# A change to a kernel

A Trainium2 kernel in Tile. Each change is traced through the code before it is run; then its result is given, and at the end why.

## The inputs

From the reference program:

~~~python
D_MODEL = 1024
BATCH = 1
SEQ = 1024
DEPTH = 1
D_MIX = 2 * D_MODEL
D_POOL = D_MIX // 2
D_MLSTM = D_MIX - D_POOL
POOL_WINDOWS = (2, 4, 8, 16)
N_POOL_GROUPS = len(POOL_WINDOWS)
POOL_GROUP_DIM = D_POOL // N_POOL_GROUPS
N_HEADS = 4
HEAD_DIM = D_MLSTM // N_HEADS
QKV_BLOCK = 4
N_QKV_BLOCKS = D_MLSTM // QKV_BLOCK
CONV_WIDTH = 5
CHUNK = 128
N_DIRS = 2
EPS = 1e-6
NEG_INF = -1e30
D_MIX_2 = D_MODEL
HEAD_DIM_2 = 64
W_A = D_MIX_2 // 4
W_B = D_MIX_2 // 4
W_C = D_MIX_2 - W_A - W_B
N_HEADS_A = W_A // HEAD_DIM_2
N_Q_HEADS = W_C // HEAD_DIM_2
GQA_GROUP = 4
N_KV_HEADS = N_Q_HEADS // GQA_GROUP
KV_W = N_KV_HEADS * HEAD_DIM_2
CONV_WIDTH_2 = 31
CONV_PAD = CONV_WIDTH_2 // 2
WINDOW = 128
BLOCK = 128
N_BUCKETS = 32
MAX_DISTANCE = 128
LN_EPS = 1e-5
NEG_INF_2 = -1e30
DEEPNORM_ALPHA = (2 * DEPTH) ** 0.25
DEEPNORM_BETA = (8 * DEPTH) ** -0.25
SPLITS = (W_A, W_A, W_A,
          W_B, W_B, W_B,
          W_C, KV_W, KV_W, W_C)
_drawn_inputs = setup_inputs
def setup_inputs(seed=0):
    out = dict(first_inputs(seed))
    for name, value in second_inputs(seed + 1).items():
        if name != "x":
            out[name + "_2"] = value
    return out
def setup_inputs(seed=0):
    import zlib
    import numpy as np
    out = dict(_drawn_inputs(seed))
    spreads = {}
    factors = {'conv_b': 3.953,
     'ln_in_b_2': 2.77,
     'gmlp_ln_g_2': 8.0,
     'gmlp_ln_b_2': 53.043,
     'b_spatial_2': 6.273,
     'conv_b_2': 8.0,
     'conv_ln_g_2': 8.0,
     'conv_ln_b_2': 39.963,
     'attn_sink_2': 64.0,
     'rel_bias_2': 5.475,
     'post_ln_b_2': 2.737}
    for name, (base, spread) in spreads.items():
        noise = np.random.default_rng([zlib.crc32(name.encode()), seed]).standard_normal(out[name].shape)
        drawn = base * np.exp(spread * noise) if base else spread * noise
        out[name] = __import__('jax').numpy.asarray(drawn.astype(out[name].dtype))
    for name, factor in factors.items():
        out[name] = (out[name] * factor).astype(out[name].dtype)
    return out
~~~

## The kernel

This version passes the check below. Parts that the changes do not touch are left out, as marked.

~~~python
import math
from contextlib import ExitStack, contextmanager
import numpy as np
import concourse.bass as bass
import concourse.tile as tile
from concourse import mybir
F32 = mybir.dt.float32
F32R = mybir.dt.float32r
BF16 = mybir.dt.bfloat16
AF = mybir.ActivationFunctionType
ALU = mybir.AluOpType
DRAM = bass.MemoryType.DRAM
PSUM = bass.MemoryType.PSUM
P = 128
S = 1024
NJ = S // P
D = 1024
KD = D // P
NH = 4
HD = 256
WINDOWS = (2, 4, 8, 16)
QB = 3
ET = mybir.EngineType
EPS = 1e-6
LN_EPS = 1e-5
BIG = 1e30
ALPHA = 2.0 ** 0.25
GELU_C = math.sqrt(2.0 / math.pi)
V_GIN, V_PSC, V_CB, V_MHW, V_SKIP, V_CW = 0, 8, 16, 24, 32, 40
V_CW2, V_CB2, V_CLG, V_CLB, V_EDGE = 80, 142, 144, 146, 148
NV = 208
class Net:
    def __init__(self, tc, a, out, dbg=None):
        self.tc, self.nc, self.a, self.out, self.dbg = tc, tc.nc, a, out, dbg or {}
        self.uid = 0
        self.pb = {"b": 4, "pj": 4}
    def name(self, s):
        self.uid += 1
        return f"{s}_{self.uid}"
    def pool(self, stack, name, side="left", bufs=1):
        return stack.enter_context(
            self.tc.tile_pool(name=name, bufs=bufs, side=side, reuse_waits="tile")
        )
    def t(self, pool, shape, tag, dt=F32, bufs=None):
        return pool.tile(shape, dt, tag=tag, name=self.name(tag), bufs=bufs)
    def bank(self, tag="b"):
        return self.ps.tile([P, 512], F32, tag=tag, name=self.name(tag), bufs=self.pb[tag])
    @contextmanager
    def in_order(self, *engines):
        bb = self.nc.cur_bb.bb
        n = len(bb.instructions)
        yield
        last = {}
        dep = mybir.DependencyInfo(mybir.DependencyClass.NoSync, mybir.DependencyReason.DATA)
        for i in bb.instructions[n:]:
            if i.engine in engines:
                if i.engine in last:
                    self.tc.add_manual_dep(i, last[i.engine], dep, reason="order")
                last[i.engine] = i.name
    def load(self, dst, src):
        self.nc.sync.dma_start(dst, src)
    def split(self, src, hi, lo, lo_eng):
        self.nc.scalar.activation(hi, src, AF.Copy)
        lo_eng.tensor_tensor(lo, src, hi.bitcast(F32), ALU.subtract)
    def mm(self, *args, **kw):
        self.nc.tensor.matmul(*args, **kw)
    def tr(self, out, in_, n=P):
        self.nc.tensor.transpose(out, in_, self.ident[:n, :n])
    def slot(self, dt=F32):
        return self.t(self.ws, [P, KD, P], "w", dt)
    def weight(self, src, lo_eng=None):
        raw = self.slot()
        self.load(raw[:], src)
        return self.split_weight(raw, lo_eng)
    def split_weight(self, raw, lo_eng=None):
        hi = self.slot(F32R)
        lo = self.slot(F32R)
        self.split(raw[:], hi[:], lo[:], lo_eng or self.nc.gpsimd)
        return hi, lo
    def half_t(self, b, wts, xhi, xlo, h):
        whi, wlo = wts
        sl = slice(h * 512, (h + 1) * 512)
        n = 0
        for w, x in ((whi, xhi), (whi, xlo), (wlo, xhi)):
            for k in range(KD):
                self.mm(b[:], w[:, k, :], x[:, k, sl], start=n == 0, stop=n == 3 * KD - 1)
                n += 1
    def proj_t(self, src, xhi, xlo, lo_eng=None):
        wts = self.weight(src, lo_eng)
        banks = [self.bank("pj"), self.bank("pj")]
        for h in range(2):
            self.half_t(banks[h], wts, xhi, xlo, h)
        return banks
    def proj_t2(self, srcs, xhi, xlo, between=None):
        wts = [self.weight(x) for x in srcs]
        banks = [[self.bank("pj"), self.bank("pj")] for _ in srcs]
        for h in range(2):
            for b, w in zip(banks, wts):
                self.half_t(b[h], w, xhi, xlo, h)
            if h == 0 and between:
                between()
        return banks
    def rsqrt(self, out, in_, n):
        self.nc.gpsimd.tensor_tensor(
            out, in_, self.mhalf[:, 0:1].to_broadcast([P, n]), ALU.pow
        )
    def setup(self, stack):
        nc, a = self.nc, self.a
        c = self.pool(stack, "const")
        self.ps = stack.enter_context(self.tc.tile_pool(name="ps", bufs=3, space=PSUM))
        self.dram = stack.enter_context(
            self.tc.tile_pool(name="dram", bufs=1, space=DRAM)
        )
        self.cst = self.t(c, [P, 3 * P], "cst")
        self.ident = self.cst[:, 0:P]
        self.mask = [self.cst[:, P : 2 * P], self.cst[:, 2 * P : 3 * P]]
        self.vec = self.t(c, [P, NV], "vec")
        self.mhalf = self.t(c, [P, 1], "mhalf")
        self.hvec = self.t(c, [P, V_EDGE], "hvec")
        d = self.dram
        self.d_h = d.tile([S, D], F32, name="d_h")
        self.d_x2 = d.tile([S, D], F32, name="d_x2")
        self.d_q = d.tile([KD, P, S], F32, name="d_q")
        self.d_qq = d.tile([4, 2, P, S], F32, name="d_qq")
        self.d_v = d.tile([NJ, P, D], F32, name="d_v")
        self.d_c = d.tile([NJ, P, D], F32, name="d_c")
        self.d_wz = d.tile([KD, P, S], F32, name="d_wz")
        self.d_sk = d.tile([KD, P, S], F32, name="d_sk")
        self.d_m = d.tile([2, NJ, NH, P], F32, name="d_m")
        self.d_w = d.tile([2, NJ, NH, P], F32, name="d_w")
        self.d_dc = d.tile([2, NH, NJ], F32, name="d_dc")
        self.d_bias = d.tile([8, P, 512], F32, name="d_bias")
    def consts(self):
        nc, a = self.nc, self.a
        nc.vector.memset(self.mhalf[:], -0.5)
        self.load(self.cst[:], a["consts"])
# ... lines 137 to 197 left out
    def zgate(self, banks, out):
        nc = self.nc
        for h in range(2):
            sl = slice(h * 512, h * 512 + 512)
            nc.scalar.activation(out[:, sl], banks[h][:], AF.Tanh, scale=0.5)
            nc.vector.scalar_tensor_tensor(
                out[:, sl], out[:, sl], 1.0, banks[h][:], ALU.add, ALU.mult
            )
    def pool_branch(self, uhi, ulo, yhi, ylo):
        nc, a = self.nc, self.a
        PADL = 8
        with ExitStack() as st:
            pu = self.pool(st, "poolu", side="right")
            def padded():
                u = self.t(pu, [P, S + 16], "u", bufs=2)
                nc.gpsimd.memset(u[:, 0:PADL], 0.0)
                nc.gpsimd.memset(u[:, PADL + S :], 0.0)
                return u
            def evac(u, h, bank):
                nc.scalar.activation(u[:, PADL + h * 512 : PADL + h * 512 + 512], bank[:], AF.Copy)
# ... lines 218 to 222 left out
            def pooled(g):
                if g == 3:
                    return first
                srcs = []
                for i in range(2):
                    banks = self.proj_t(a["w_in"][2 * g + i], uhi, ulo)
                    u = padded()
                    for h in range(2):
                        evac(u, h, banks[h])
                    srcs.append(u)
                return srcs
# ... lines 234 to 266 left out
            def zproj(g):
                zz = []
                for i in range(2):
                    banks = self.proj_t(a["w_in"][8 + 2 * g + i], uhi, ulo)
                    z = self.t(p, [P, S], "z", bufs=3)
                    self.zgate(banks, z)
                    zz.append(z)
                return zz
# ... lines 275 to 334 left out
    def mx_branch(self, uhi, ulo, cT, sts, gacc):
        nc, a = self.nc, self.a
        with ExitStack() as st:
# ... lines 338 to 341 left out
            def fold(i):
# ... lines 343 to 349 left out
                A = self.t(p, [P, P], "A", bufs=2)
# ... lines 351 to 452 left out
    def gates(self, gacc, gsm):
        nc, a = self.nc, self.a
        R = 36
        DR = (slice(0, 4), slice(32, 36))
# ... lines 457 to 460 left out
            def rows(tag):
                return self.t(p, [R, NJ, P], tag)
# ... lines 463 to 489 left out
            def flat(x, d):
                v = x[DR[d]].rearrange("r j t -> r (j t)")
                return v if d == 0 else v[:, ::-1]
# ... lines 493 to 546 left out
    def ln_head_out(self, p, hs, j):
        nc = self.nc
        st6 = self.t(p, [P, NH, 6], "st6", bufs=2)
        mv = self.t(p, [P, NH, 2], "mv", bufs=2)
        for h in range(NH):
            nc.vector.bn_stats(st6[:, h, :], hs[:, j, h * HD : (h + 1) * HD])
            nc.vector.bn_aggr(mv[:, h, :], st6[:, h, :])
        rs = self.t(p, [P, NH], "rs", bufs=2)
        ve = self.t(p, [P, NH], "ve", bufs=2)
        nc.vector.tensor_scalar(ve[:], mv[:, :, 1], EPS, None, ALU.add)
        self.rsqrt(rs[:], ve[:], NH)
        return mv, rs
    def ln_head_apply(self, p, hs, j, mv, rs):
        nc = self.nc
        nb = self.t(p, [P, NH], "nb", bufs=2)
        nc.vector.scalar_tensor_tensor(nb[:], mv[:, :, 0], -1.0, rs[:], ALU.mult, ALU.mult)
        for h in range(NH):
            sl = slice(h * HD, (h + 1) * HD)
            nc.scalar.activation(
                hs[:, j, sl], hs[:, j, sl], AF.Identity, bias=nb[:, h : h + 1], scale=rs[:, h : h + 1]
            )
    def ln_head_load(self, sts, free, j):
        tk = slice(j * P, (j + 1) * P)
        res = []
        for src in (self.d_wz, self.d_sk):
            if len(free) < 4:
                t = self.slot()
                parts = [t[:, 0:4, :], t[:, 4:8, :]]
            else:
                parts = [sts[:, free[q], :, :] for q in range(2)]
                free += free[:2]
                del free[:2]
            for q, x in enumerate(parts):
                self.load(x, src[4 * q : 4 * q + 4, :, tk].rearrange("k p t -> p k t"))
            res.append([x.rearrange("p k t -> p (k t)") for x in parts])
        return res
    def ln_head_t(self, hs, j, wz, sk):
        nc = self.nc
        for q in range(2):
            b = self.bank()
            for k in range(4):
                self.tr(b[:, k * P : (k + 1) * P], hs[:, j, (4 * q + k) * P : (4 * q + k + 1) * P])
            o = hs[:, j, q * 512 : (q + 1) * 512]
            nc.vector.tensor_tensor(o, b[:], wz[q], ALU.mult)
            nc.gpsimd.tensor_tensor(o, o, sk[q], ALU.add)
    def mlstm(self, hs, sts, om):
        nc = self.nc
        with ExitStack() as st:
            pb = self.pool(st, "mlsb", side="right")
            run = ExitStack()
            p = self.pool(run, "mls", side="right")
            pq = self.pool(run, "mlsq", side="right")
            self.background(om.early(pb))
            C = {}
            for d in range(2):
                for h in range(NH):
                    C[d, h] = self.t(pb, [P, 2, HD + 2], f"C{d}{h}")
            vts = [self.t(p, [P, NH, HD + 2], f"vt{q}") for q in range(2)]
            for v in vts:
                nc.gpsimd.memset(v[:, :, HD : HD + 1], 1.0)
                nc.gpsimd.memset(v[:, :, HD + 1 : HD + 2], -1.0)
            def fetch(step, d):
                j = step if d == 0 else NJ - 1 - step
                tk = slice(j * P, (j + 1) * P)
                mb = self.t(p, [P, NH, P], "mb", bufs=2)
# ... lines 612 to 628 left out
            def prep(step, d, mb, cn, qt, wb):
                j = step if d == 0 else NJ - 1 - step
                rc = d * 4
                late = step >= NJ // 2
                vt = vts[1 - d if late else d]
                if step != NJ // 2:
                    self.load(vt[:, :, 0:HD], self.d_v[j].rearrange("p (h e) -> p h e", h=NH))
# ... lines 636 to 645 left out
                if qt is not None:
                    q4 = qt[:].rearrange("p (h k) t -> p h k t", k=2)
                    for k in range(2):
                        nc.gpsimd.tensor_tensor(q4[:, :, k, :], q4[:, :, k, :], wb[:], ALU.mult)
                if cn is not None:
                    for h in range(NH):
# ... lines 652 to 656 left out
            def core(step, d, vt, pt, cn, qt, mid):
                j = step if d == 0 else NJ - 1 - step
                rc = d * 4
                for h in range(NH):
                    if h == 2 and mid:
                        mid()
                    b = self.bank("pj")
                    o = b[:, 0 : HD + 2]
                    self.mm(o, pt[:, h, :], vt[:, h, :], start=True, stop=step == 0)
                    if step > 0:
                        for k in range(2):
                            self.mm(o, qt[:, 2 * h + k, :], C[d, h][:, k, :], start=False, stop=k == 1)
                    den = self.t(p, [P, 1], "den", bufs=4)
                    nc.vector.tensor_scalar(
# ... lines 671 to 674 left out
                    if step < NJ // 2:
                        nc.scalar.activation(hsl, b[:, 0:HD], AF.Copy, scale=den[:])
                    else:
                        nc.vector.scalar_tensor_tensor(hsl, b[:, 0:HD], den[:], hsl, ALU.mult, ALU.add)
                    if step == NJ - 1:
                        continue
                    x = (d * NH + h) * NJ + j
                    for k in range(2):
                        sb = self.bank()
                        c0 = h * HD + k * P
                        self.mm(sb[:, 0 : HD + 2], cn[:, c0 : c0 + P], vt[:, h, :], start=True, stop=True)
                        if step == 0:
                            nc.scalar.activation(C[d, h][:, k, :], sb[:, 0 : HD + 2], AF.Copy)
                        else:
                            nc.vector.scalar_tensor_tensor(
                                C[d, h][:, k, :],
# ... lines 691 to 698 left out
            ahead = [fetch(*u) for u in units[:2]]
            nxt = prep(*units[0], *ahead.pop(0))
            fin, mid, free = None, None, []
            order = ExitStack()
            for i, u in enumerate(units):
                if i == 4:
                    order.enter_context(self.in_order(ET.SP, ET.Activation))
                cur = nxt
                if i + 1 < len(units):
                    nxt = prep(*units[i + 1], *ahead.pop(0))
                if i + 2 < len(units):
                    ahead.append(fetch(*units[i + 2]))
                buf = self.ln_head_load(sts, free, fin) if mid else None
                j = core(*u, *cur, mid)
                if i in (1, 3, 5, 7, 9, 10, 12, 13, 14):
                    self.tick(1)
                if i >= NJ and i % 2:
                    free += [NJ - 1 - u[0], u[0]]
                if i + 1 == len(units):
# ... lines 718 to 723 left out
                if u[0] >= NJ // 2:
                    fin = j
                    st = self.ln_head_out(pb, hs, j)
                    mid = lambda j=j, st=st: self.ln_head_apply(pb, hs, j, *st)
            buf = self.ln_head_load(sts, free, fin)
            self.tick(1)
# ... lines 730 to 732 left out
    def ln_stats(self, p, x):
        nc = self.nc
        st6 = self.t(p, [P, 2, 6], "ls6", bufs=2)
        mv = self.t(p, [P, 2], "lmv", bufs=2)
        for q in range(2):
            nc.vector.bn_stats(st6[:, q, :], x[:, q * 512 : (q + 1) * 512])
        nc.vector.bn_aggr(mv[:], st6[:].rearrange("p a b -> p (a b)"))
        return mv
    def ln_apply(self, x, mu, rs, g, b):
        nc = self.nc
        nc.vector.scalar_tensor_tensor(x, x, mu, g, ALU.subtract, ALU.mult)
        nc.vector.scalar_tensor_tensor(x, x, rs, b, ALU.mult, ALU.add)
    def bcast_row(self, pool, r, tag):
        t = self.t(pool, [P, D], tag)
        self.load(t[:], self.a["rows"][r : r + 1, :].to_broadcast([P, D]))
        return t
    def background(self, gen):
        self.bg = gen
    def tick(self, n=None):
        while self.bg is not None and (n is None or n > 0):
            try:
                next(self.bg)
            except StopIteration:
                self.bg = None
            if n is not None:
                n -= 1
    def conf_front(self, p, xhi, xlo, acc, first):
        nc, a = self.nc, self.a
        yps = []
        def conv():
            for i in range(2):
                cw = V_CW2 + 31 * i
                nc.vector.tensor_scalar(
                    acc[:, i, :], yps[i][:, 0:S], self.hvec[:, cw : cw + 1], self.vec[:, V_CB2 + i : V_CB2 + i + 1], ALU.mult, ALU.add
                )
                yield
                for k in range(1, 31):
                    nc.vector.scalar_tensor_tensor(
                        acc[:, i, :], yps[i][:, k : k + S], self.hvec[:, cw + k : cw + k + 1], acc[:, i, :], ALU.mult, ALU.add
                    )
                    yield
        for i in range(2):
            tb = self.t(p, [P, S], "tb", bufs=1)
            bb, ba = first if i == 0 else self.proj_t2([a["w_in_2"][13], a["w_in_2"][11]], xhi, xlo)
            yp = self.t(p, [P, S + 30], f"yp{i}", bufs=1)
            nc.gpsimd.memset(yp[:, 0:15], 0.0)
# ... lines 779 to 789 left out
    def conf_back(self, acc):
        nc = self.nc
        with ExitStack() as st:
            p = self.pool(st, "conf")
            mv = self.t(p, [P, NJ, 2], "cmv")
            yn = self.t(p, [P, NJ, HD], "yn")
            for j in range(NJ):
# ... lines 797 to 799 left out
                nc.scalar.activation(yn[:, j, :], b[:, 0:HD], AF.Copy)
                st6 = self.t(p, [P, 6], "cs6", bufs=2)
                nc.vector.bn_stats(st6[:], yn[:, j, :])
                nc.vector.bn_aggr(mv[:, j, :], st6[:])
            yield
            ve = self.t(p, [P, NJ], "cve")
            rs = self.t(p, [P, NJ], "crs")
            nc.vector.tensor_scalar(ve[:], mv[:, :, 1], LN_EPS, None, ALU.add)
            self.rsqrt(rs[:], ve[:], NJ)
            for j in range(NJ):
                nc.vector.tensor_scalar(
                    yn[:, j, :], yn[:, j, :], mv[:, j, 0:1], rs[:, j : j + 1], ALU.subtract, ALU.mult
                )
            hg = self.hvec
# ... lines 814 to 827 left out
    def gelu2(self, p, out, z):
        nc = self.nc
        n = z.shape[-1]
        t1 = self.t(p, [P, 512], "g1", bufs=3)[:, 0:n]
        nc.scalar.activation(t1, z, AF.Square)
        nc.vector.tensor_scalar(t1, t1, 0.044715, 1.0, ALU.mult, ALU.add)
        nc.vector.tensor_tensor(t1, t1, z, ALU.mult)
        nc.scalar.activation(t1, t1, AF.Tanh, scale=GELU_C)
        nc.vector.scalar_tensor_tensor(out, t1, 1.0, z, ALU.add, ALU.mult)
    def spatial(self, xhi, xlo, y2):
        nc, a = self.nc, self.a
        with ExitStack() as st:
# ... lines 840 to 857 left out
            for j in range(NJ):
# ... lines 859 to 861 left out
                for x, w in ((xhi, hi), (xhi, lo), (xlo, hi)):
                    for k in range(KD):
                        self.mm(b[:, 0:HD], x[:, k, tk], w[:, k, :], start=n == 0, stop=n == 3 * KD - 1)
                        n += 1
                o = gv[:, j, :]
                nc.scalar.activation(o, b[:, 0:HD], AF.Copy)
                self.gelu2(p, o, o)
                st6 = self.t(p, [P, 6], "as6", bufs=2)
                mv = self.t(p, [P, 2], "amv", bufs=2)
                rs = self.t(p, [P, 1], "ars", bufs=2)
                ve = self.t(p, [P, 1], "ave", bufs=2)
                nc.vector.bn_stats(st6[:], o)
                nc.vector.bn_aggr(mv[:], st6[:])
                nc.vector.tensor_scalar(ve[:], mv[:, 1:2], 0.25, LN_EPS, ALU.mult, ALU.add)
                self.rsqrt(rs[:], ve[:], 1)
                nc.vector.tensor_scalar(rs[:], rs[:], 0.5, None, ALU.mult)
                self.ln_apply(o, mv[:, 0:1], rs[:], lg[:], lb[:])
                self.tick(1)
            for i in range(2):
# ... lines 881 to 890 left out
            for i in range(2):
                for q in range(2):
                    b = self.bank()
                    for c in range(4):
                        for hh in range(2):
                            h = 2 * i + hh
                            self.mm(
                                b[hh * 64 : hh * 64 + 64, c * P : (c + 1) * P],
                                gv[:, 4 * q + c, h * 64 : h * 64 + 64],
# ... lines 900 to 912 left out
    def kv_proj(self, xhi, xlo, kh, kl, vn):
        nc, a = self.nc, self.a
        banks = self.proj_t(a["w_in_2"][4], xhi, xlo)
        for flip in range(2):
            for h in range(2):
                sl = slice(h * 512, h * 512 + 512)
                for kv in range(2):
                    r = slice(kv * 64, kv * 64 + 64)
                    o = slice(64 - kv * 64, 128 - kv * 64) if flip else r
                    nc.scalar.activation(kh[o, kv, sl], banks[h][r, :], AF.Copy)
            for h in range(2):
                sl = slice(h * 512, h * 512 + 512)
                for kv in range(2):
                    r = slice(kv * 64, kv * 64 + 64)
                    o = slice(64 - kv * 64, 128 - kv * 64) if flip else r
                    nc.vector.tensor_tensor(kl[o, kv, sl], banks[h][r, :], kh[o if flip else r, kv, sl].bitcast(F32), ALU.subtract)
        self.tick(6)
        vT = self.slot()
# ... lines 931 to 936 left out
    def v_back(self, vT, vn):
        nc = self.nc
        for q in range(2):
            b = self.bank()
            for n in range(4):
                self.tr(b[:, n * P : (n + 1) * P], vT[:, 4 * q + n, :])
            b4 = b[:].rearrange("p (n g e) -> p n g e", n=4, g=2)
            hi, lo = vn[:, 4 * q : 4 * q + 4, :, 0:64], vn[:, 4 * q : 4 * q + 4, :, 64:128]
            nc.scalar.activation(hi, b4, AF.Copy)
            nc.vector.tensor_tensor(lo, b4, hi.bitcast(F32), ALU.subtract)
    def q_proj(self, i, xhi, xlo):
        nc, a = self.nc, self.a
        banks = self.proj_t(a["w_in_2"][i], xhi, xlo)
        hi, lo = self.slot(F32R), self.slot(F32R)
        for h in range(2):
# ... lines 952 to 954 left out
            nc.vector.scalar_tensor_tensor(
                lo[:, sl, :], x, 0.125, hi[:, sl, :].bitcast(F32), ALU.mult, ALU.subtract
            )
        d = self.d_qq[i].rearrange("e p t -> (e p) t")
# ... lines 959 to 961 left out
    def att_prep(self, p, n):
        nc = self.nc
        tq = slice(n * P, (n + 1) * P)
        qe, qo = (self.t(p, [P, 4, P], x, F32R, bufs=2) for x in ("qe", "qo"))
        for e, x in enumerate((qe, qo)):
            self.load(x[:].bitcast(F32), self.d_qq[:, e, :, tq].rearrange("i p t -> p i t"))
        small = [self.t(p, [P, 8], t, bufs=3) for t in ("mx", "sm", "nm", "es", "rd")]
        k0 = max(n - 1, 0) * P
        k1 = min(n + 2, NJ) * P
        return n, qe, qo, k0, k1 - k0, k0 - (n - 1) * P, small
    def att_scores(self, p, st, g, bias, sink, kh, kl):
# ... lines 973 to 976 left out
        for h in range(4 * g, 4 * g + 4):
            b = self.bank()
            q, hr = (qe, slice(0, 64)) if h % 2 == 0 else (qo, slice(64, 128))
            self.mm(b[:, 0:nk], q[:, h // 2, :], kh[:, g, k0 : k0 + nk], start=True, stop=False)
            self.mm(b[:, 0:nk], q[hr, h // 2, :], kl[hr, g, k0 : k0 + nk], start=False, stop=True)
            s = self.t(p, [P, 384], "s", bufs=8)
            nc.vector.tensor_tensor_reduce(
# ... lines 984 to 994 left out
        nc.vector.tensor_scalar(nm[:, gs], mx[:, gs], -1.0, None, ALU.mult)
        nc.vector.tensor_tensor(es[:, gs], sink[:, gs], mx[:, gs], ALU.subtract)
        return sc
    def att_exp(self, st, g, sc):
        nc = self.nc
        n, qe, qo, k0, nk, bo, (mx, sm, nm, es, rd) = st
        gs = slice(4 * g, 4 * g + 4)
        nc.scalar.activation(es[:, gs], es[:, gs], AF.Exp)
        for i, s in enumerate(sc):
            h = 4 * g + i
            nc.scalar.activation(
                s[:, 0:nk], s[:, 0:nk], AF.Exp, bias=nm[:, h : h + 1], accum_out=sm[:, h : h + 1]
            )
    def att_norm(self, st, g, sc):
        nc = self.nc
        n, qe, qo, k0, nk, bo, (mx, sm, nm, es, rd) = st
        gs = slice(4 * g, 4 * g + 4)
        nc.vector.tensor_tensor(rd[:, gs], sm[:, gs], es[:, gs], ALU.add)
        nc.vector.reciprocal(rd[:, gs], rd[:, gs])
        for i, s in enumerate(sc):
            h = 4 * g + i
            nc.gpsimd.tensor_scalar(s[:, 0:nk], s[:, 0:nk], rd[:, h : h + 1], 0.5, ALU.mult, ALU.mult)
    def att_tr(self, p, st, g, sc):
# ... lines 1018 to 1021 left out
        pl = self.t(p, [P, 3, 4, P], "pl", F32R)
        for i, s in enumerate(sc):
            b = self.bank()
            for q in range(nb):
# ... lines 1026 to 1028 left out
            nc.scalar.activation(ph[:, 0:nb, o, :], b3, AF.Copy)
            nc.vector.tensor_tensor(pl[:, 0:nb, o, :], b3, ph[:, 0:nb, o, :].bitcast(F32), ALU.subtract)
        return ph, pl
    def att_pv(self, st, g, sc, ph, pl, vn, y2):
# ... lines 1033 to 1037 left out
        for x in (ph, pl):
            for q in range(nb):
                self.mm(ob[:], vn[:, k0 // P + q, g, :], x[:, q, :, :], start=m == 0, stop=m == 2 * nb - 1)
                m += 1
        t = sc[-1]
# ... lines 1043 to 1046 left out
        y = y2[:, 4 + 2 * g : 6 + 2 * g, n * P : (n + 1) * P]
        return lambda: nc.gpsimd.tensor_tensor(y, y, t[:, 0:256].rearrange("p (a t) -> p a t", t=P), ALU.mult)
    def att_start(self, p, kh, kl):
        a = self.a
        bias = self.t(p, [P, 8, 384], "bias")
        d = self.d_bias[:]
        self.load(
            bias[:], bass.AP(tensor=d.tensor, offset=d.offset + 127, ap=[[511, P], [P * 512, 8], [1, 384]])
        )
        sink = self.t(p, [P, 8], "sink")
        self.load(sink[:], a["sink"][None, :].to_broadcast([P, 8]))
        return bias, sink, kh, kl
    def att_out(self, p1, common, vn, y2, xhi, xlo, xst):
        nc, a = self.nc, self.a
        with ExitStack() as st:
            p = self.pool(st, "att")
            def scores(b, g):
                return self.att_scores(p, b, g, *common)
            gates = {}
            ws = {}
            def tiles(pool, c, kh):
                ws[c, kh] = [self.t(pool, [P, 4, 512], f"f{x}{c}{kh}", F32R) for x in ("hi", "lo")]
            def convert(c, kh, q, eng):
                raw = self.slot()[:].rearrange("p (m k) c -> p m k c", m=2)
                m = 4 * c + 2 * q
                self.load(raw, a["w_out_2"][m : m + 2, :, 4 * kh : 4 * kh + 4, :].rearrange("m p k c -> p m k c"))
                hi, lo = (x[:, :, q * 256 : q * 256 + 256].rearrange("p k (m c) -> p m k c", c=P) for x in ws[c, kh])
                self.split(raw, hi, lo, eng)
            def gate(i, h):
                if h == 0:
                    gates[i] = self.weight(a["w_in_2"][6 + i]), [self.bank("pj"), self.bank("pj")]
                w, banks = gates[i]
                self.half_t(banks[h], w, xhi, xlo, h)
                if h:
                    self.zgate(banks, y2[:, 4 + i, :])
                    ready.append(i)
                    settle()
            blk = [self.att_prep(p1, 0)]
            live = {}
            ready, late, normed = [], [], []
            def store(j, x, rs):
                for c in range(2):
                    sl = slice(c * 512, c * 512 + 512)
                    nc.vector.scalar_tensor_tensor(x[:, sl], x[:, sl], rs[:], pb[:, sl], ALU.mult, ALU.add)
                    self.load(self.out[j * P : (j + 1) * P, sl], x[:, sl])
            def settle():
                for i, f in [x for x in late if x[0] in ready]:
                    f()
                late[:] = [x for x in late if x[0] not in ready]
            def unit(u):
                if u < 2 * NJ:
                    n, g = divmod(u, 2)
                    live[u] = blk[n], g, scores(blk[n], g)
                    if g == 0 and n + 1 < NJ:
                        blk.append(self.att_prep(p1, n + 1))
            def stage(u, first=None, second=None):
                if u - 1 in live:
                    pt = self.att_tr(p, *live[u - 1])
                if u in live:
                    self.att_exp(*live[u])
                    self.att_norm(*live[u])
                if first:
                    first()
                if u - 1 in live:
                    g = live[u - 1][1]
                    gated = self.att_pv(*live.pop(u - 1), *pt, vn, y2)
                    late.append((2 * g + 1, gated))
                    settle()
                with self.in_order(ET.DVE):
                    unit(u + 1)
                    if normed:
                        store(*normed.pop())
                if second:
                    second()
            unit(0)
            gate(0, 0)
            stage(0, lambda: gate(0, 1), lambda: gate(1, 0))
            stage(1, lambda: gate(1, 1), lambda: gate(2, 0))
            tiles(self.pool(st, "w2a"), 0, 0)
            for q in range(2):
                convert(0, 0, q, nc.gpsimd)
            stage(2, lambda: gate(2, 1), lambda: gate(3, 0))
            stage(3, lambda: gate(3, 1))
            xst.close()
            r = self.pool(st, "w2", side="right")
            for c, kh in ((0, 1), (1, 0), (1, 1)):
                tiles(r, c, kh)
            for q in range(2):
                convert(0, 1, q, nc.vector)
            pg, pb = self.bcast_row(r, 3, "row3"), self.bcast_row(r, 4, "row4")
            def start(j):
                yh, yl = self.slot(F32R), self.slot(F32R)
                self.split(y2[:, :, j * P : (j + 1) * P], yh[:], yl[:], nc.gpsimd)
                x = self.t(r, [P, D], "x2l", bufs=2)
                self.load(x[:], self.d_x2[j * P : (j + 1) * P, :])
                return yh, yl, x
            def part(c, kh, yh, yl, x):
                if kh == 0:
                    gates[c] = self.bank("pj")
                b = gates[c]
                hi, lo = ws[c, kh]
                n = 12 * kh
                for yy, w in ((yh, hi), (yh, lo), (yl, hi)):
                    for k in range(4):
                        self.mm(b[:], yy[:, 4 * kh + k, :], w[:, k, :], start=n == 0, stop=n == 3 * KD - 1)
                        n += 1
                if kh:
                    sl = slice(c * 512, c * 512 + 512)
                    nc.vector.scalar_tensor_tensor(x[:, sl], x[:, sl], ALPHA, b[:], ALU.mult, ALU.add)
            def finish(j, x):
                mv = self.ln_stats(r, x)
                ve = self.t(r, [P, 1], "lve", bufs=2)
                rs = self.t(r, [P, 1], "lrs", bufs=2)
                nc.vector.tensor_scalar(ve[:], mv[:, 1:2], LN_EPS, None, ALU.add)
                self.rsqrt(rs[:], ve[:], 1)
                for c in range(2):
                    sl = slice(c * 512, c * 512 + 512)
                    nc.vector.scalar_tensor_tensor(x[:, sl], x[:, sl], mv[:, 0:1], pg[:, sl], ALU.subtract, ALU.mult)
                return j, x, rs
            lag = 4
            done = []
            def second(c, y):
                part(c, 1, *y)
                if done:
                    normed.append(finish(*done.pop()))
            for u in range(4, 2 * NJ + lag):
                j, c = divmod(u - lag, 2)
                if j < 0:
                    stage(u)
                else:
                    if c == 0:
                        y = start(j)
                    stage(u, lambda: part(c, 0, *y), lambda: second(c, y))
                    if c:
                        done.append((j, y[2]))
                if u < 5:
                    for x in range(4):
                        convert(1, x // 2, x % 2, nc.vector)
            store(*finish(*done.pop()))
    def build(self):
        with ExitStack() as top:
            self.setup(top)
            self.ws = self.pool(top, "ws", bufs=6)
            hp = self.pool(top, "hp", side="right")
            ust = ExitStack()
            up = self.pool(ust, "up")
            uhi = self.t(up, [P, KD, S], "uhi", F32R)
            ulo = self.t(up, [P, KD, S], "ulo", F32R)
            with ExitStack() as st:
                yp = self.pool(st, "yp", side="right")
                yhi = self.t(hp, [P, KD, S], "big", F32R)
                ylo = self.t(yp, [P, KD, S], "ylo", F32R)
                self.pool_branch(uhi, ulo, yhi, ylo)
                self.out_pool(yhi, ylo)
            sst = ExitStack()
            gsm = self.pool(sst, "gsm", side="right")
            sts = self.t(gsm, [P, NJ, NH, P], "sts")
            cT = self.t(hp, [P, KD, S], "big")
            gap = self.pool(ust, "gap")
            gacc = self.t(gap, [P, NJ, 16], "gacc")
            self.mx_branch(uhi, ulo, cT, sts, gacc)
            self.mz_branch(uhi, ulo, cT, gacc, gsm)
            ust.close()
            hs = self.t(hp, [P, NJ, D], "big")
            with ExitStack() as st:
                om = OutM(self, st, hs)
                self.mlstm(hs, sts, om)
                sst.close()
                xst = ExitStack()
                xp = self.pool(xst, "xp", side="right")
                x2hi = self.t(xp, [P, KD, S], "x2hi", F32R)
                x2lo = self.t(xp, [P, KD, S], "x2lo", F32R)
                rest = om.rest(x2hi, x2lo)
                with self.in_order(ET.Pool):
                    next(rest)
                first = self.proj_t2([self.a["w_in_2"][q] for q in (12, 10)], x2hi, x2lo, lambda: next(rest, None))
            y2 = self.t(hp, [P, KD, S], "big")
            with ExitStack() as keep:
                kp = self.pool(keep, "attk")
                kh = self.t(kp, [P, 2, S], "kh", F32R)
                kl = self.t(kp, [P, 2, S], "kl", F32R)
                vn = self.t(kp, [P, NJ, 2, P], "vn", F32R)
                cst = ExitStack()
                cf = self.pool(cst, "confa", side="right")
# ... lines 1231 to 1238 left out
                for i in range(4):
                    self.q_proj(i, x2hi, x2lo)
                    if i == 0:
                        self.v_back(vT, vn)
                        self.tick()
                    else:
                        next(back, None)
                for i in range(2):
# ... lines 1247 to 1252 left out
class OutM:
    def __init__(self, net, st, hs):
        self.n, self.hs, self.st = net, hs, st
        self.hp = net.pool(st, "wmh")
        self.pw = net.pool(st, "wmw")
        self.w = {}
        self.ys = {}
        self.open = {}
    def tiles(self, pool, c, kh):
        n = self.n
        self.w[c, kh] = [n.t(pool, [P, 4, 512], f"m{x}{c}{kh}", F32R) for x in ("hi", "lo")]
    def fetch(self, raws, c, kh, q):
        n = self.n
        raw = n.t(raws, [P, KD, P], "rw", bufs=2)[:].rearrange("p (m k) c -> p m k c", m=2)
        n.load(raw, n.a["w_out"][1, 4 * c + 2 * q : 4 * c + 2 * q + 2, :, 4 * kh : 4 * kh + 4, :].rearrange("m p k c -> p m k c"))
        return raw
    def convert(self, raw, c, kh, q, eng):
        hi, lo = (
            x[:, :, q * 256 : q * 256 + 256].rearrange("p k (m c) -> p m k c", c=P) for x in self.w[c, kh]
        )
        self.n.split(raw, hi, lo, eng)
    def start(self, j, eng=None):
        n = self.n
        yh, yl = n.slot(F32R), n.slot(F32R)
        n.split(self.hs[:, j, :].rearrange("p (k t) -> p k t", t=P), yh[:], yl[:], eng or n.nc.gpsimd)
        self.ys[j] = [yh, yl, None]
    def fetch_h(self, j):
        n = self.n
        h = n.t(self.hp, [P, D], "h", bufs=2)
        n.load(h[:], n.d_h[j * P : (j + 1) * P, :])
        self.ys[j][2] = h
    def part(self, j, c, kh):
        n = self.n
        yh, yl, _ = self.ys[j]
        if kh == 0:
            self.open[j, c] = n.bank("pj")
        b = self.open[j, c]
        hi, lo = self.w[c, kh]
        i = 12 * kh
        for yy, w in ((yh, hi), (yh, lo), (yl, hi)):
            for k in range(4):
                n.mm(b[:], yy[:, 4 * kh + k, :], w[:, k, :], start=i == 0, stop=i == 23)
                i += 1
    def add(self, j, c):
        h = self.ys[j][2]
        sl = slice(c * 512, c * 512 + 512)
        self.n.nc.vector.tensor_tensor(h[:, sl], h[:, sl], self.open.pop((j, c))[:], ALU.add)
    def half(self, j, c):
        self.part(j, c, 0)
        self.part(j, c, 1)
        self.add(j, c)
    def finish(self, j):
        n, nc = self.n, self.n.nc
        h = self.ys[j][2]
        p = self.hp
        go, g2, b2 = self.rows
        ss = n.t(p, [P, 2], "ss", bufs=2)
        for c in range(2):
            sl = slice(c * 512, c * 512 + 512)
            nc.scalar.activation(n.bank()[:], h[:, sl], AF.Square, accum_out=ss[:, c : c + 1])
        nc.vector.tensor_tensor(h[:], h[:], go[:], ALU.mult)
        mv = n.ln_stats(p, h)
        v = n.t(p, [P, 3], "v", bufs=2)
        nc.vector.tensor_tensor(v[:, 0:1], ss[:, 0:1], ss[:, 1:2], ALU.add)
        nc.vector.tensor_scalar(v[:, 0:1], v[:, 0:1], 1.0 / D, EPS, ALU.mult, ALU.add)
        nc.vector.reciprocal(v[:, 1:2], v[:, 0:1])
        nc.vector.tensor_scalar(v[:, 1:2], mv[:, 1:2], v[:, 1:2], LN_EPS, ALU.mult, ALU.add)
        n.rsqrt(v[:, 0:2], v[:, 0:2], 2)
        nc.vector.tensor_tensor(v[:, 2:3], v[:, 0:1], v[:, 1:2], ALU.mult)
        n.ln_apply(h[:], mv[:, 0:1], v[:, 2:3], g2[:], b2[:])
        n.load(n.d_x2[j * P : (j + 1) * P, :], h[:])
    def xpose(self, j):
        n, nc = self.n, self.n.nc
        h = self.ys[j][2]
        tk = slice(j * P, (j + 1) * P)
        for q in range(2):
            b = n.bank()
            for k in range(4):
                n.tr(b[:, k * P : (k + 1) * P], h[:, (4 * q + k) * P : (4 * q + k + 1) * P])
            b3 = b[:].rearrange("p (k t) -> p k t", t=P)
            hi = self.xhi[:, 4 * q : 4 * q + 4, tk]
            nc.scalar.activation(hi, b3, AF.Copy)
            nc.vector.tensor_tensor(self.xlo[:, 4 * q : 4 * q + 4, tk], b3, hi.bitcast(F32), ALU.subtract)
    def early(self, raws):
        n = self.n
        for c, kh in ((0, 0), (0, 1), (1, 0)):
            self.tiles(self.pw, c, kh)
            for q in range(2):
                self.convert(self.fetch(raws, c, kh, q), c, kh, q, n.nc.gpsimd if q else n.nc.vector)
                yield
        for j in (4, 3):
# ... lines 1344 to 1347 left out
        self.start(5)
        self.last = [self.fetch(raws, 1, 1, q) for q in range(2)]
    def bridge(self):
        n = self.n
        p = n.pool(self.st, "wmc")
        self.tiles(p, 1, 1)
        for q in range(2):
            self.convert(self.last[q], 1, 1, q, n.nc.vector)
        self.part(4, 1, 0)
        self.part(3, 1, 0)
        yield
        self.part(5, 0, 0)
        self.part(5, 0, 1)
        self.part(5, 1, 0)
        yield
        self.rows = [n.bcast_row(p, r, f"row{r}") for r in range(3)]
    def rest(self, xhi, xlo):
        self.xhi, self.xlo = xhi, xlo
        order = (4, 3, 5, 2, 1, 0, 6, 7)
        for i, j in enumerate(order):
            if i >= 3:
                self.fetch_h(j)
                self.half(j, 0)
                self.half(j, 1)
            else:
                self.part(j, 1, 1)
                if i == 2:
                    self.xpose(order[0])
                    self.fetch_h(j)
                    self.add(j, 0)
                self.add(j, 1)
            self.finish(j)
            if i + 3 < NJ:
                self.start(order[i + 3], self.n.nc.vector if i == 0 else None)
            if i >= 2:
                self.xpose(order[i - 1])
        yield
        self.xpose(order[-1])
def _layout(i):
    f = np.float32
    def arr(n):
        return np.asarray(i[n])
    def mt(w):
        k, m = w.shape
        return w.reshape(k // P, P, m // P, P).transpose(2, 1, 0, 3)
# ... lines 1393 to 1402 left out
    def blk(w, tr):
        if tr:
            w = w.transpose(0, 2, 1)
        r = np.zeros((KD, P, P), f)
        w = w.reshape(KD, 32, 4, 4)
        for n in range(32):
            r[:, 4 * n : 4 * n + 4, 4 * n : 4 * n + 4] = w[:, n]
        return r
# ... lines 1411 to 1414 left out
    def ch(a):
        return np.asarray(a).reshape(-1, P).T
    edge = np.zeros((4, 15), f)
    for n, w in enumerate(WINDOWS):
        left = (w - 1) // 2
        right = w - 1 - left
# ... lines 1421 to 1425 left out
    out["vec"] = np.concatenate(
        [
            ch(arr("norm_in_g")[0]), ch(arr("pool_scale")[0]), ch(arr("conv_b")[0]), ch(arr("mh_norm_w")[0]),
            ch(arr("skip_w")[0]), cw, cw2, ch(arr("conv_b_2")[0]), ch(arr("conv_ln_g_2")[0]),
            ch(arr("conv_ln_b_2")[0]), np.tile(edge.reshape(1, 60), (P, 1)),
# ... lines 1431 to 1452 left out
def kernel(**inputs):
# ... lines 1454 to 1458 left out
    for n, a in data.items():
        arrays[f"in_{n}_dram"] = a
        aps[n] = nc.dram_tensor(f"in_{n}_dram", a.shape, mybir.dt.from_np(a.dtype), kind="ExternalInput").ap()
    out = nc.dram_tensor("out_0_dram", (S, D), F32, kind="ExternalOutput").ap()
# ... lines 1463 to 1467 left out
~~~

## The check

Each version is built for the chip and then run in the instruction-level simulator with its race detector on. The run must end, and the outputs must be finite and agree with the reference within bounds. A version can fail by a data race, a semaphore race, a deadlock, NaN or inf, wrong values, a read of memory that it has not written, or a refusal by the build. The simulator fills memory that was never written with NaN and refuses most reads of bytes that still belong to an earlier tile. Tile gives a tile its slot at its first write; tiles of one tag take their slots in the order in which the code first writes them, while other ready work may be reordered; a deadlock over slots is found when the kernel is built.

## Change 1, to the kernel above

~~~diff
--- before.py
+++ after.py
@@ -1140,19 +1140,19 @@
                 x = self.t(r, [P, D], "x2l", bufs=2)
                 self.load(x[:], self.d_x2[j * P : (j + 1) * P, :])
                 return yh, yl, x
-            def part(c, kh, yh, yl, x):
-                if kh == 0:
+            def part(c, kh, yh, yl, x, cols=slice(0, 512)):
+                if kh == 0 and cols.start == 0:
                     gates[c] = self.bank("pj")
-                b = gates[c]
+                b = gates[c][:, cols]
                 hi, lo = ws[c, kh]
                 n = 12 * kh
                 for yy, w in ((yh, hi), (yh, lo), (yl, hi)):
                     for k in range(4):
-                        self.mm(b[:], yy[:, 4 * kh + k, :], w[:, k, :], start=n == 0, stop=n == 3 * KD - 1)
+                        self.mm(b, yy[:, 4 * kh + k, :], w[:, k, cols], start=n == 0, stop=n == 3 * KD - 1)
                         n += 1
                 if kh:
-                    sl = slice(c * 512, c * 512 + 512)
-                    nc.vector.scalar_tensor_tensor(x[:, sl], x[:, sl], ALPHA, b[:], ALU.mult, ALU.add)
+                    sl = slice(c * 512 + cols.start, c * 512 + cols.stop)
+                    nc.vector.scalar_tensor_tensor(x[:, sl], x[:, sl], ALPHA, b, ALU.mult, ALU.add)
             def finish(j, x):
                 mv = self.ln_stats(r, x)
                 ve = self.t(r, [P, 1], "lve", bufs=2)
@@ -1169,6 +1169,27 @@
                 part(c, 1, *y)
                 if done:
                     normed.append(finish(*done.pop()))
+            def last(c, y):
+                x = y[2]
+                st6 = self.t(r, [P, 4, 6], "lt6")
+                mv = self.t(r, [P, 2], "lmv", bufs=2)
+                ve = self.t(r, [P, 1], "lve", bufs=2)
+                rs = self.t(r, [P, 1], "lrs", bufs=2)
+                q4 = [slice(q * 256, q * 256 + 256) for q in range(4)]
+                for q in range(2):
+                    for kh in range(2):
+                        part(c, kh, *y, cols=q4[q])
+                for q in range(4):
+                    nc.vector.bn_stats(st6[:, q, :], x[:, q4[q]])
+                nc.vector.bn_aggr(mv[:], st6[:].rearrange("p a b -> p (a b)"))
+                nc.vector.tensor_scalar(ve[:], mv[:, 1:2], LN_EPS, None, ALU.add)
+                self.rsqrt(rs[:], ve[:], 1)
+                for q, e in enumerate((nc.vector, nc.vector, nc.vector, nc.gpsimd)):
+                    e.scalar_tensor_tensor(x[:, q4[q]], x[:, q4[q]], mv[:, 0:1], pg[:, q4[q]], ALU.subtract, ALU.mult)
+                for q, e in enumerate((nc.vector, nc.vector, nc.vector, nc.gpsimd)):
+                    e.scalar_tensor_tensor(x[:, q4[q]], x[:, q4[q]], rs[:], pb[:, q4[q]], ALU.mult, ALU.add)
+                for sl in (slice(0, 512), q4[2], q4[3]):
+                    self.load(self.out[S - P : S, sl], x[:, sl])
             for u in range(4, 2 * NJ + lag):
                 j, c = divmod(u - lag, 2)
                 if j < 0:
@@ -1176,13 +1197,15 @@
                 else:
                     if c == 0:
                         y = start(j)
-                    stage(u, lambda: part(c, 0, *y), lambda: second(c, y))
+                    if u + 1 < 2 * NJ + lag:
+                        stage(u, lambda: part(c, 0, *y), lambda: second(c, y))
+                    else:
+                        last(c, y)
                     if c:
                         done.append((j, y[2]))
                 if u < 5:
                     for x in range(4):
                         convert(1, x // 2, x % 2, nc.vector)
-            store(*finish(*done.pop()))
     def build(self):
         with ExitStack() as top:
             self.setup(top)
~~~

### Trace

1. The diff, hunk by hunk.
- Hunk 1: `part` gains `cols`; it takes a "pj" bank only when `kh == 0 and cols.start == 0`; matmul output, `w[:, k, cols]` and the residual add are cut to `cols`.
- Hunk 2: new `last(c, y)`. New tile `lt6` [P, 4, 6] in pool `r`, reused tags `lmv`, `lve`, `lrs`; four `part` calls of 256 columns; statistics; two rounds of `scalar_tensor_tensor`, the fourth of each on `nc.gpsimd`; three stores to `self.out[S - P : S]`.
- Hunk 3: the final trip calls `last` in place of `stage` (and so in place of `second`); the closing `store(*finish(*done.pop()))` is removed.

2. `part` with the default `cols=slice(0, 512)`. `cols.start == 0`, so the bank is taken at `kh == 0` as before, `b` covers all 512 columns, and `sl` is `c*512 .. c*512+512`. Trips u = 4..18 issue the same instructions.

3. The loop range. `2 * NJ + lag` = 20, so u runs 4..19, j = (u-4)//2, c = (u-4)%2. `u + 1 < 20` holds up to u = 18. Only u = 19 (j = 7, c = 1) goes to `last(1, y)`, with `y` from `start(7)` at u = 18.

4. Do all row blocks reach `self.out`? `store` is called inside `stage` from `normed.pop()`; `normed` is filled in `second` from `done.pop()`.
- u = 4: j = 0, c = 0; `done` empty.
- u = 5: after the stage, `done` = [0].
- u = 6: `second` runs `finish(0)`, `normed` = [0].
- u = 7: `stage` runs `store(0)`; then `done` = [1].
- In general finish(j) is at u = 2j+6 and store(j) at u = 2j+7. Middle trip: finish(3) at u = 12, store(3) at u = 13.
- u = 17: store(5); `done` = [6].
- u = 18: `normed` is empty at the store point; `second(0, y)` runs `finish(6)`, `normed` = [6].
- u = 19: store(6) was part of `stage(19)`. Now `last` runs, and it holds no `normed.pop()`.
The removed tail line stored block 7 only, and `last` replaces that. Block 6 is left: rows 768..895 of `self.out` are never written, and its scale and bias step never runs. Memory never written holds NaN, so in a run the output is non-finite in those rows on every schedule.

5. What else went with `stage(19)`? `live` holds units below 16 only; unit 15 is popped in `stage(16)`. At u = 19 `u - 1` = 18 and `u` = 19 are not in `live`, and `unit(20)` does nothing. `settle` has nothing new. `second` at u = 19 found `done` empty after u = 18. The `in_order(ET.DVE)` edges covered only the store instructions. The loss is store(6) alone.

6. Does the unread tile of block 6 block a slot? `lrs` has `bufs=2`: rs5 (read by store(5)), rs6 (written by `rsqrt` at u = 18, now with no reader), rs7 in `last`. rs7 can take the slot of rs5, released after store(5) at u = 17. `lmv` and `lve`: tile 7 takes the slot of tile 5, whose readers finished in finish(5). `x2l` with `bufs=2`: x7, loaded at u = 18, takes the slot of x5, free after store(5); x6 ends with the writes of finish(6). No release waits on a later instruction, so no cycle over slots forms.

7. PSUM flags in `last`. Order: (q=0, kh=0), (q=0, kh=1), (q=1, kh=0), (q=1, kh=1). For each q, n runs 0..11 then 12..23; `start` at n = 0, `stop` at n = 23. The bank is taken once, at q = 0, kh = 0. Is the first group harmed by the second `start`? The Trainium skill, "PSUM — Partial Sum Buffer", states that a first matmul clears the written-bits of the whole bank but not the data, and that matmuls complete in program order. Group 0 (columns 0..255) ends at n = 23 before group 1 (256..511) starts, so two groups are never open together, and columns 0..255 keep their sums.

8. Bank conflict? The VectorE read of `b` columns 0..255 follows group 0, and group 1 writes columns 256..511 of the same bank. The same page warns that disjoint columns of one bank still collide. Both accesses are views of one tile, `gates[1]`, and Tile serializes same-bank pairs of two engines within a tensor; the pair is ordered.

9. Indices in `last`. With c = 1, `sl` is 512..768 and 768..1024 of `x`; `w[:, k, cols]` indexes a [P, 4, 512] tile within range. Columns 0..511 of `x` got the residual at u = 18 by `part(0, 1, ...)`. Four `bn_stats` calls write `st6[:, 0..3, :]` in full before `bn_aggr` reads 24 values; the four chunks are of equal size, 256. `ve`, `rs` are written before use. `pg`, `pb` were loaded by `bcast_row` earlier. The stores cover 0..512, 512..768, 768..1024 of rows 896..1023, which is j = 7. Block 7 is computed and stored completely.

10. Space. `lt6` is 4 × 6 × 4 = 96 bytes a partition; the total cannot be formed because pools in `build` are partly left out.

11. Is `nc.gpsimd.scalar_tensor_tensor` legal? Operands: `x[:, 768:1024]`, `mv[:, 0:1]`, `pg`, `rs`, `pb`, all in SBUF pool `r`, float32, starting at partition 0; the ban on PSUM for GpSimd is not touched. The two GpSimd calls follow each other on the same partitions, so each core reads what it wrote itself, and Tile tracks the dependency. Whether the instruction exists on that engine is the open question. The printed code issues on GpSimd `memset`, `tensor_tensor` and `tensor_scalar`, and puts every `scalar_tensor_tensor` on `nc.vector`. The Trainium skill names this instruction only in "VectorE: DVE Perf Modes"; whether GpSimd accepts two tensors plus a pointer scalar in this form, the Trainium skill does not say. The step stays open: a refusal at build is possible and is not shown by any printed line.

12. Weighing. Two candidates remain. A refusal of the GpSimd instruction in step 11 would be met first, at build, but it rests on behaviour of the builder that no line shows. The missing store of step 4 follows from the printed loop and occurs on every schedule: nothing reads the unwritten rows inside the kernel, so the run ends, and rows 768..895 of the output keep the NaN fill. The certain fault ranks above the possible one. The forecast is a failure by NaN in the output, with a build refusal as the second candidate.

Verdict before the run: it produces NaN or inf (chance of passing: 2 in 100).

### Result

The version was refused by the build.

~~~text
ValueError: I-10318: Engine Pool is invalid for TensorScalarPtr instruction. Must be DVE. A scalar_tensor_tensor runs only on the Vector engine (DVE), and the compiler refuses the program. Use nc.vector.scalar_tensor_tensor
  line 1487, in kernel: Net(tc, aps, out).build()
  line 1275, in build: self.att_out(p1, common, vn, y2, x2hi, x2lo, xst)
  line 1203, in att_out: last(c, y)
  line 1188, in last: e.scalar_tensor_tensor(x[:, q4[q]], x[:, q4[q]], mv[:, 0:1], pg[:, q4[q]], ALU.subtract, ALU.mult)
~~~

## Trying a fix

Step 11 left open what I-10318 settles: Pool refuses `e.scalar_tensor_tensor` at line 1188, and the second loop repeats it. The fourth quarter needs `tensor_scalar` and `tensor_tensor`, which printed code already issues on GpSimd, so its work stays there. Step 4's missing store of block 6 needs `store(*normed.pop())` in `last`.

~~~diff
--- before.py
+++ after.py
@@ -1171,4 +1171,5 @@
                     normed.append(finish(*done.pop()))
             def last(c, y):
+                store(*normed.pop())
                 x = y[2]
                 st6 = self.t(r, [P, 4, 6], "lt6")
@@ -1185,8 +1186,12 @@
                 nc.vector.tensor_scalar(ve[:], mv[:, 1:2], LN_EPS, None, ALU.add)
                 self.rsqrt(rs[:], ve[:], 1)
-                for q, e in enumerate((nc.vector, nc.vector, nc.vector, nc.gpsimd)):
-                    e.scalar_tensor_tensor(x[:, q4[q]], x[:, q4[q]], mv[:, 0:1], pg[:, q4[q]], ALU.subtract, ALU.mult)
-                for q, e in enumerate((nc.vector, nc.vector, nc.vector, nc.gpsimd)):
-                    e.scalar_tensor_tensor(x[:, q4[q]], x[:, q4[q]], rs[:], pb[:, q4[q]], ALU.mult, ALU.add)
+                for q in range(3):
+                    nc.vector.scalar_tensor_tensor(x[:, q4[q]], x[:, q4[q]], mv[:, 0:1], pg[:, q4[q]], ALU.subtract, ALU.mult)
+                o = x[:, q4[3]]
+                nc.gpsimd.tensor_scalar(o, o, mv[:, 0:1], rs[:], ALU.subtract, ALU.mult)
+                nc.gpsimd.tensor_tensor(o, o, pg[:, q4[3]], ALU.mult)
+                nc.gpsimd.tensor_tensor(o, o, pb[:, q4[3]], ALU.add)
+                for q in range(3):
+                    nc.vector.scalar_tensor_tensor(x[:, q4[q]], x[:, q4[q]], rs[:], pb[:, q4[q]], ALU.mult, ALU.add)
                 for sl in (slice(0, 512), q4[2], q4[3]):
                     self.load(self.out[S - P : S, sl], x[:, sl])
~~~

Every `scalar_tensor_tensor` is now on `nc.vector`, and the GpSimd quarter computes (x - mean) * rs * g + b, the same formula with another rounding order. Block 6 is stored before block 7 is finished. New risks are a GpSimd `tensor_scalar` with two pointer scalars, which no printed line issues, and the space for the 96 bytes of `lt6`, which the refusal hid. Both seem small. Chance of passing: 86 in 100.

The patched version passed the check.

The run confirms that the fourth quarter builds on GpSimd as `tensor_scalar` plus two `tensor_tensor`, and that the outputs agree within bounds; the patched version was not run on a chip. It cures the fault. It gives up the fused form there: three GpSimd instructions in place of two, with another rounding order. Moving that quarter to `nc.vector` would be another mend. No run tested the `store(*normed.pop())` hunk alone.

## Why change 1 failed

The deciding rule, that `scalar_tensor_tensor` runs only on the Vector engine, comes from the message. Before the change the same arithmetic stood in `finish` and `store` on `nc.vector`, which kept it legal.

For the second fault the rule is that a queued block still has to be drained when the trip that stored it is replaced. That its absence gives NaN in the output follows from the code; not run.

On a chip. The build refuses this version, so no program exists and nothing reaches a chip.

The trace in hindsight. Step 11 found the line and left it open; step 12 ranked it wrongly: "The certain fault ranks above the possible one." That assumed, without a check, that GpSimd more likely accepts the instruction than not. Step 11 had itself recorded the evidence: the printed code "puts every `scalar_tensor_tensor` on `nc.vector`", and it issues on GpSimd only `memset`, `tensor_tensor` and `tensor_scalar`, as in `ln_head_t` and `att_norm`. Legal memory and dtype were checked; they say nothing about whether the engine has the instruction. A build refusal also precedes anything in the run, so it deserved first place once it was likelier than not.

The counts of steps 3 and 4 hold: finish(6) at u = 18, store(6) lost with `stage(19)`, rows 768..895. The 96 bytes of step 10 hold. Step 7 is borne out by the check: the patched version keeps both 256-column groups in one bank, and its outputs agree.

To carry over. When a change moves an instruction to an engine that issues it nowhere else in the kernel, check that the engine has the instruction before anything else; `scalar_tensor_tensor` builds only on `nc.vector`. Such a refusal comes before any fault that needs a run.
